# A change to a kernel

A Trainium2 kernel in Tile. Each change is traced through the code before it is run; then its result is given, and at the end why.

## The inputs

From the reference program:

~~~python
D_MODEL = 1024
BATCH = 1
SEQ = 1024
DEPTH = 1
HEAD_DIM = 64
N_Q_HEADS = 8
N_KV_HEADS = 2
WINDOW = 128
ATT_BLOCK = 128
N_BUCKETS = 32
MAX_DISTANCE = 128
REC_HEADS = 4
REC_KEY_DIM = 128
REC_VAL_DIM = 128
REC_CHUNK = 64
D_FF = 2816
PLE_DIM = 256
EPS = 1e-6
ATT_Q_W = N_Q_HEADS * HEAD_DIM
ATT_KV_W = N_KV_HEADS * HEAD_DIM
REC_K_W = REC_HEADS * REC_KEY_DIM
REC_V_W = REC_HEADS * REC_VAL_DIM
IN_W = ATT_Q_W + 2 * ATT_KV_W + 2 * REC_K_W + 2 * REC_V_W + 2 * D_MODEL
kernel_name = "hybrid_swa_hgrn2_macaron_block"
_drawn_inputs = setup_inputs
def setup_inputs(seed: int = 0) -> dict:
    key = jax.random.key(seed)
    ks = jax.random.split(key, 24)
    f32 = jnp.float32
    def nrm(k, shape, scale):
        return jax.random.normal(k, shape, f32) * scale
    def gain(k, shape):
        return 1.0 + 0.05 * jax.random.normal(k, shape, f32)
    return {
        "x": nrm(ks[0], (BATCH, SEQ, D_MODEL), 1.0),
        "p": nrm(ks[1], (DEPTH, BATCH, SEQ, PLE_DIM), 1.0),
        "rel_bias": nrm(ks[2], (N_BUCKETS, N_Q_HEADS), 0.5),
        "lb_param": nrm(ks[3], (DEPTH + 1, REC_K_W), 1.0),
        "norm_ffn1": gain(ks[4], (DEPTH, D_MODEL)),
        "w_ffn1_in": nrm(ks[5], (DEPTH, D_MODEL, 2 * D_FF), D_MODEL ** -0.5),
        "w_ffn1_out": nrm(ks[6], (DEPTH, D_FF, D_MODEL), D_FF ** -0.5),
        "norm_mix": gain(ks[7], (DEPTH, D_MODEL)),
        "w_in": nrm(ks[8], (DEPTH, D_MODEL, IN_W), D_MODEL ** -0.5),
        "attn_sinks": nrm(ks[9], (DEPTH, N_Q_HEADS), 1.0),
        "rec_norm": gain(ks[10], (DEPTH, REC_VAL_DIM)),
        "w_att_proj": nrm(ks[11], (DEPTH, ATT_Q_W, D_MODEL), ATT_Q_W ** -0.5),
        "w_rec_proj": nrm(ks[12], (DEPTH, REC_V_W, D_MODEL), REC_V_W ** -0.5),
        "w_out": nrm(ks[13], (DEPTH, D_MODEL, D_MODEL), D_MODEL ** -0.5),
        "norm_ffn2": gain(ks[14], (DEPTH, D_MODEL)),
        "w_ffn2_in": nrm(ks[15], (DEPTH, D_MODEL, 2 * D_FF), D_MODEL ** -0.5),
        "w_ffn2_out": nrm(ks[16], (DEPTH, D_FF, D_MODEL), D_FF ** -0.5),
        "norm_ple": gain(ks[17], (DEPTH, D_MODEL)),
        "w_ple_gate": nrm(ks[18], (DEPTH, D_MODEL, D_MODEL), D_MODEL ** -0.5),
        "w_ple_proj": nrm(ks[19], (DEPTH, PLE_DIM, D_MODEL), PLE_DIM ** -0.5),
        "norm_final": gain(ks[20], (D_MODEL,)),
    }
def setup_inputs(seed=0):
    import zlib
    import numpy as np
    out = dict(_drawn_inputs(seed))
    spreads = {}
    factors = {'norm_ffn1': 2.678,
     'attn_sinks': 8.0,
     'rec_norm': 3.9,
     'norm_ffn2': 3.284,
     'norm_ple': 54.312,
     'rel_bias': 3.733}
    for name, (base, spread) in spreads.items():
        noise = np.random.default_rng([zlib.crc32(name.encode()), seed]).standard_normal(out[name].shape)
        drawn = base * np.exp(spread * noise) if base else spread * noise
        out[name] = __import__('jax').numpy.asarray(drawn.astype(out[name].dtype))
    for name, factor in factors.items():
        out[name] = (out[name] * factor).astype(out[name].dtype)
    return out
~~~

## The kernel

This version passes the check below.

~~~python
from contextlib import ExitStack
import concourse.bass as bass
import concourse.tile as tile
from concourse import bass_utils, mybir
from concourse._compat import with_exitstack
F32 = mybir.dt.float32
F32R = mybir.dt.float32r
I32 = mybir.dt.int32
AF = mybir.ActivationFunctionType
ALU = mybir.AluOpType
AX = mybir.AxisListType
P = 128
T = 1024
HB = 512
D = 1024
DC = D // P
DFF = 2816
FC = DFF // P
PLE = 256
EPS = 1e-6
NEG = -1e30
ATT_SCALE = 64 ** -0.5
C_AQ, C_AK, C_AV, C_RQ, C_RF, C_RI, C_RG, C_GA, C_GB = 0, 512, 640, 768, 1280, 1792, 2304, 2816, 3840
NB = T // P
HALVES = (slice(0, HB), slice(HB, T))
R_FFN1, R_MIX, R_FFN2, R_PLE, R_FINAL, R_LB0, R_LB1, R_REC = 0, 8, 16, 24, 32, 40, 44, 48
N_ROWS = 49
@with_exitstack
def kernel_body(ctx: ExitStack, tc: tile.TileContext, x, p, rel_bias, lb_param, norm_ffn1, w_ffn1_in,
                      w_ffn1_out, norm_mix, w_in, attn_sinks, rec_norm, w_att_proj, w_rec_proj, w_out,
                      norm_ffn2, w_ffn2_in, w_ffn2_out, norm_ple, w_ple_gate, w_ple_proj, norm_final,
                      c_ident, c_onehot, c_negrow, c_levels, out):
    nc = tc.nc
    const = ctx.enter_context(tc.tile_pool(name="const", bufs=1))
    blk_pool = ctx.enter_context(tc.tile_pool(name="blk", bufs=38))
    stage = ctx.enter_context(tc.tile_pool(name="stage", bufs=3))
    scr_pool = ctx.enter_context(tc.tile_pool(name="scr", bufs=5))
    small = ctx.enter_context(tc.tile_pool(name="small", bufs=3))
    psum = ctx.enter_context(tc.tile_pool(name="psum", bufs=8, space=bass.MemoryType.PSUM))
    dram = ctx.enter_context(tc.tile_pool(name="dram", bufs=1, space=bass.MemoryType.DRAM))
    def blk(dt=F32, name="blk"):
        return blk_pool.tile([P, T], dt, name=name, tag="blk")
    def scr(name="scr"):
        return scr_pool.tile([P, HB], F32, name=name, tag="scr")
    def bank():
        return psum.tile([P, HB], F32, name="ps", tag="ps")
    def f32(t):
        return t.bitcast(F32)
    ident = const.tile([P, P], F32, name="ident")
    nc.sync.dma_start(ident, c_ident)
    levels = const.tile([P, 7 * 64], I32, name="levels")
    ones = const.tile([P, 1], F32, name="ones")
    nc.vector.memset(ones, 1.0)
    def split(src, dt_hi, dt_lo, hi_eng=None, lo_eng=None):
        (hi_eng or nc.scalar.copy)(dt_hi, src)
        (lo_eng or nc.vector).tensor_sub(dt_lo, src, f32(dt_hi))
    def load_w(src, kc):
        raw = stage.tile([P, kc * P], F32, name="wraw", tag="wraw")
        if callable(src):
            src(raw)
        else:
            nc.sync.dma_start(raw.rearrange("p (k c) -> p k c", c=P), src)
        hi = stage.tile([P, kc * P], F32R, name="whi", tag="whi")
        lo = stage.tile([P, kc * P], F32R, name="wlo", tag="wlo")
        split(raw, hi, lo)
        return hi, lo
    def passes(w, k, xhi, xlo):
        wh = w[0][:, k * P:(k + 1) * P]
        wl = w[1][:, k * P:(k + 1) * P]
        return (wh, xhi[k]), (wh, xlo[k]), (wl, xhi[k])
    def gemm_steps(w, kc, xhi, xlo, ps):
        for k in range(kc):
            for n, (wk, xk) in enumerate(passes(w, k, xhi, xlo)):
                for b in range(2):
                    nc.tensor.matmul(ps[b], wk, xk[:, HALVES[b]], start=(k == 0 and n == 0),
                                     stop=(k == kc - 1 and n == 2))
            yield
    def gemm(src, kc, xhi, xlo):
        w = load_w(src, kc)
        ps = [bank(), bank()]
        for _ in gemm_steps(w, kc, xhi, xlo, ps):
            pass
        return ps
    def cols(w, c, n=P, k0=0, kc=DC):
        return w[k0 * P:(k0 + kc) * P, c:c + n].rearrange("(k p) c -> p k c", p=P)
    def stats(acc, n_feat, name):
        ps = bank()
        for t in range(NB):
            nc.tensor.matmul(ps[:, t:t + 1], acc[:, t * P:(t + 1) * P], ones, start=True, stop=True)
        v = small.tile([P, NB], F32, name="st_v", tag="st_v")
        nc.vector.tensor_scalar(v, ps[:, 0:NB], 1.0 / n_feat, EPS, ALU.mult, ALU.add)
        s = small.tile([P, NB], F32, name="st_s", tag="st_s")
        nc.scalar.activation(s, v, AF.Sqrt)
        r = small.tile([P, NB], F32, name="st_r", tag="st_r")
        nc.vector.reciprocal(r, s)
        for _ in range(2):
            r2 = small.tile([P, NB], F32, name="st_r2", tag="st_r2")
            nc.vector.tensor_mul(r2, r, r)
            nc.vector.tensor_mul(r2, r2, v)
            nc.vector.tensor_scalar(r2, r2, -0.5, 1.5, ALU.mult, ALU.add)
            rn = small.tile([P, NB], F32, name="st_r", tag="st_r")
            nc.vector.tensor_mul(rn, r, r2)
            r = rn
        return r
    def bcast(r, name):
        rb = blk(name=name)
        for b in range(2):
            ps = bank()
            for t in range(4):
                nc.tensor.transpose(ps[:, t * P:(t + 1) * P], r[:, 4 * b + t:4 * b + t + 1].to_broadcast([P, P]),
                                    ident)
            nc.scalar.copy(rb[:, HALVES[b]], ps)
        return rb
    def add_square(acc, h, c):
        if c == 0:
            nc.scalar.activation(acc, h, AF.Square)
        else:
            for sl in HALVES:
                sq = scr("sq")
                nc.scalar.activation(sq, h[:, sl], AF.Square)
                nc.gpsimd.tensor_add(acc[:, sl], acc[:, sl], sq)
    def prep(h, gcol, name):
        hi = blk(F32R, name + "h")
        lo = blk(F32R, name + "l")
        for sl in HALVES:
            nc.scalar.activation(hi[:, sl], h[:, sl], AF.Copy, scale=gcol)
            nc.vector.scalar_tensor_tensor(lo[:, sl], h[:, sl], gcol, f32(hi)[:, sl], ALU.mult, ALU.subtract)
        return hi, lo
    xcol = []
    for c in range(DC):
        r = blk(name="xcol")
        nc.sync.dma_start(r.rearrange("p (t q) -> p t q", q=P),
                          x[0, :, c * P:(c + 1) * P].rearrange("(t p) q -> p t q", p=P))
        xcol.append(r)
    rows = const.tile([64, P], F32, name="rows")
    for r0, src in ((R_FFN1, norm_ffn1), (R_MIX, norm_mix), (R_FFN2, norm_ffn2), (R_PLE, norm_ple)):
        nc.scalar.dma_start(rows[r0:r0 + DC, :], src.rearrange("o (c q) -> (o c) q", q=P))
    nc.scalar.dma_start(rows[R_FINAL:R_FINAL + DC, :], norm_final.rearrange("(c q) -> c q", q=P))
    nc.scalar.dma_start(rows[R_LB0:R_LB0 + 8, :], lb_param.rearrange("l (c q) -> (l c) q", q=P))
    nc.scalar.dma_start(rows[R_REC:R_REC + 1, :], rec_norm)
    nc.scalar.dma_start(levels, c_levels)
    rel_t = const.tile([32, 8], F32, name="rel_t")
    nc.scalar.dma_start(rel_t, rel_bias)
    onehot = blk(name="onehot")
    nc.scalar.dma_start(onehot[0:32, 0:384], c_onehot)
    nc.scalar.dma_start(onehot[0:8, 384:768], c_negrow)
    sinks = const.tile([P, 8], F32, name="sinks")
    nc.scalar.dma_start(sinks, attn_sinks.to_broadcast([P, 8]))
    ps = bank()
    nc.tensor.transpose(ps[:, 0:N_ROWS], rows[0:N_ROWS, :], ident[0:N_ROWS, 0:N_ROWS])
    pcol = const.tile([P, N_ROWS], F32, name="pcol")
    nc.vector.tensor_copy(pcol, ps[:, 0:N_ROWS])
    def gain(r, c):
        return pcol[:, r + c:r + c + 1]
    hT = []
    acc = blk(name="acc")
    xg = []
    for c in range(DC):
        h = blk(name="hT")
        for b in range(2):
            ps = bank()
            for t in range(4):
                nc.tensor.transpose(ps[:, t * P:(t + 1) * P], xcol[c][:, (4 * b + t) * P:(4 * b + t + 1) * P], ident)
            (nc.vector.tensor_copy if b else nc.scalar.copy)(h[:, HALVES[b]], ps)
        hT.append(h)
        xg.append(prep(h, gain(R_FFN1, c), "xg"))
    for c in range(DC):
        add_square(acc, hT[c], c)
    rstd = bcast(stats(acc, D, "f1"), "rstd")
    ps = bank()
    nc.tensor.matmul(ps[0:8, 0:384], rel_t, onehot[0:32, 0:384], start=True, stop=True)
    relrow = small.tile([8, 384], F32, name="relrow", bufs=1)
    nc.vector.tensor_add(relrow, ps[0:8, 0:384], onehot[0:8, 384:768])
    reld = dram.tile([8, P * 384], F32, name="reld")
    nc.scalar.dma_start(reld.rearrange("h (r k) -> h r k", k=384),
                        relrow.rearrange("h (o k) -> h o k", o=1).to_broadcast([8, P, 384]))
    lbm = small.tile([P, 4], F32, name="lbm", bufs=1)
    nc.vector.tensor_max(lbm, pcol[:, R_LB0:R_LB0 + 4], pcol[:, R_LB1:R_LB1 + 4])
    lbe = small.tile([P, 2, 4], F32, name="lbe", bufs=1)
    for j, r in enumerate((R_LB0, R_LB1)):
        nc.vector.tensor_sub(lbe[:, j, :], pcol[:, r:r + 4], lbm)
    nc.scalar.activation(lbe, lbe, AF.Exp)
    lbs = small.tile([P, 4], F32, name="lbs", bufs=1)
    nc.vector.tensor_add(lbs, lbe[:, 0, :], lbe[:, 1, :])
    nc.vector.reciprocal(lbs, lbs)
    lb = const.tile([P, 4], F32, name="lb")
    nc.vector.tensor_mul(lb, lbe[:, 0, :], lbs)
    lb1 = const.tile([P, 4], F32, name="lb1")
    nc.vector.tensor_scalar(lb1, lb, -1.0, 1.0, ALU.mult, ALU.add)
    GROUPS = (6, 6, 5, 5)
    def swiglu(hT, xg, rstd, w_up, w_down, next_row, after):
        xhi = [a for a, _ in xg]
        xlo = [a for _, a in xg]
        f0 = 0
        nxt = []
        acc = None
        for gi, gn in enumerate(GROUPS):
            ghi, glo = [], []
            for f in range(f0, f0 + gn):
                pg = gemm(cols(w_up, f * P), DC, xhi, xlo)
                pu = gemm(cols(w_up, DFF + f * P), DC, xhi, xlo)
                gh, gl = blk(F32R, "gh"), blk(F32R, "gl")
                for b, sl in enumerate(HALVES):
                    a = scr("a")
                    nc.vector.tensor_mul(a, pg[b], rstd[:, sl])
                    nc.scalar.activation(a, a, AF.Silu)
                    u = scr("u")
                    nc.vector.tensor_mul(u, pu[b], rstd[:, sl])
                    nc.gpsimd.tensor_mul(a, a, u)
                    nc.scalar.copy(gh[:, sl], a)
                    nc.vector.tensor_sub(gl[:, sl], a, f32(gh)[:, sl])
                ghi.append(gh)
                glo.append(gl)
            last = gi == len(GROUPS) - 1
            for c in range(DC):
                ps = gemm(cols(w_down, c * P, P, f0, gn), gn, ghi, glo)
                for b, sl in enumerate(HALVES):
                    nc.vector.scalar_tensor_tensor(hT[c][:, sl], ps[b], 0.5, hT[c][:, sl], ALU.mult, ALU.add)
                if last:
                    if acc is None:
                        acc = blk(name="acc")
                    nxt.append(prep(hT[c], gain(next_row, c), "xg"))
                    add_square(acc, hT[c], c)
                    after(c)
            f0 += gn
        return nxt, acc
    hspill = dram.tile([DC, P, T], F32, name="hspill")
    def spill(c):
        nc.sync.dma_start(hspill[c], hT[c])
    xg, acc = swiglu(hT, xg, rstd, w_ffn1_in[0], w_ffn1_out[0], R_MIX, spill)
    rstd = bcast(stats(acc, D, "mix"), "rstd")
    W = w_in[0]
    xhi = [a for a, _ in xg]
    xlo = [a for _, a in xg]
    tasks = {}
    queue = []
    def proj_task(src, name):
        w = load_w(src, DC)
        ps = [bank(), bank()]
        yield from gemm_steps(w, DC, xhi, xlo, ps)
        o = blk(name=name)
        for b, sl in enumerate(HALVES):
            nc.vector.tensor_mul(o[:, sl], ps[b], rstd[:, sl])
        tasks[name] = o
    def gate_task(j, c):
        w = load_w(cols(W, (C_GA, C_GB)[j] + c * P), DC)
        ps = [bank(), bank()]
        yield from gemm_steps(w, DC, xhi, xlo, ps)
        for b, sl in enumerate(HALVES):
            o = scr("gl")
            nc.vector.tensor_mul(o, ps[b], rstd[:, sl])
            nc.sync.dma_start(gspill[j, c, :, sl], o)
    def pump(n):
        while n and queue:
            try:
                next(queue[0])
                n -= 1
            except StopIteration:
                queue.pop(0)
    def need(name):
        while name not in tasks:
            pump(1)
        return tasks.pop(name)
    def to_tok(src, name):
        o = blk(name=name)
        for b in range(2):
            ps = bank()
            for t in range(4):
                c = 4 * b + t
                nc.tensor.transpose(ps[:, t * P:(t + 1) * P], src[:, c * P:(c + 1) * P], ident)
            nc.scalar.copy(o[:, HALVES[b]], ps)
        return o
    def load_aq(i):
        def load(raw):
            rv = raw.rearrange("p (k j c) -> p k j c", j=2, c=64)
            for j in range(2):
                nc.sync.dma_start(rv[:, :, j, :], cols(W, C_AQ + (4 * j + i) * 64, 64))
        return load
    gspill = dram.tile([2, DC, P, T], F32, name="gspill")
    gates = [gate_task(j, c) for c in range(DC) for j in range(2)]
    def head_tasks(hh):
        return [proj_task(cols(W, c0 + hh * P), f"{n}{hh}")
                for n, c0 in (("ri", C_RI), ("rf", C_RF), ("rq", C_RQ), ("rg", C_RG))]
    queue += [proj_task(cols(W, C_AV), "av"), proj_task(load_aq(0), "aq0"), proj_task(cols(W, C_AK), "ak")]
    queue += [proj_task(load_aq(i), f"aq{i}") for i in range(1, 4)]
    queue += head_tasks(0) + gates[:6]
    for hh in range(1, 4):
        queue += head_tasks(hh)
    queue += gates[6:]
    bias = [blk(name="bias") for _ in range(2)]
    for j in range(2):
        src = bass.AP(reld.tensor, reld.offset + j * 4 * P * 384 + 127, [[383, P], [P * 384, 4], [1, 256]])
        nc.scalar.dma_start(bias[j].rearrange("p (h k) -> p h k", k=256), src)
    avT = need("av")
    aq = {0: need("aq0")}
    av = to_tok(avT, "av")
    ak = need("ak")
    def attention(i, u, q, dst):
        n0 = 2 * u
        s = blk(name="s")
        sv = s.rearrange("p (j n k) -> p j n k", j=2, n=2)
        for j in range(2):
            ps = bank()
            rows_ = slice(64 * j, 64 * j + 64)
            for m in range(2):
                n = n0 + m
                k0 = max(n - 1, 0) * P
                k1 = (n + 1) * P
                off = m * 256 + 256 - (k1 - k0)
                nc.tensor.matmul(ps[:, off:(m + 1) * 256], q[rows_, n * P:(n + 1) * P], ak[rows_, k0:k1],
                                 start=True, stop=True)
            bj = bias[j][:, i * 256:(i + 1) * 256]
            pv = ps.rearrange("p (n k) -> p n k", n=2)
            if n0 == 0:
                nc.vector.memset(sv[:, j, 0, 0:P], NEG)
                nc.vector.scalar_tensor_tensor(sv[:, j, 0, P:], pv[:, 0, P:], ATT_SCALE, bj[:, P:],
                                               ALU.mult, ALU.add)
                nc.vector.scalar_tensor_tensor(sv[:, j, 1, :], pv[:, 1, :], ATT_SCALE, bj, ALU.mult, ALU.add)
            else:
                nc.vector.scalar_tensor_tensor(
                    sv[:, j], pv, ATT_SCALE, bj.rearrange("p (o k) -> p o k", o=1).to_broadcast([P, 2, 256]),
                    ALU.mult, ALU.add)
        sink = sinks[:, i:i + 5:4].rearrange("p (j o) -> p j o", o=1).to_broadcast([P, 2, 2])
        m4 = small.tile([P, 2, 2], F32, name="m4", tag="m4")
        nc.vector.tensor_reduce(m4, sv, AX.X, ALU.max)
        nc.vector.tensor_max(m4, m4, sink)
        d4 = small.tile([P, 2, 2], F32, name="d4", tag="d4")
        nc.vector.tensor_sub(d4, sink, m4)
        nm4 = small.tile([P, 2, 2], F32, name="nm4", tag="nm4")
        nc.vector.tensor_scalar_mul(nm4, m4, -1.0)
        den = small.tile([P, 2, 2], F32, name="den", tag="den")
        for j in range(2):
            for m in range(2):
                nc.scalar.activation(sv[:, j, m, :], sv[:, j, m, :], AF.Exp, bias=nm4[:, j, m:m + 1],
                                     accum_out=den[:, j, m:m + 1])
        nc.scalar.activation(d4, d4, AF.Exp)
        nc.vector.tensor_add(den, den, d4)
        nc.vector.reciprocal(den, den)
        nc.vector.tensor_tensor(
            out=s.rearrange("p (a k) -> p a k", k=256), in0=s.rearrange("p (a k) -> p a k", k=256),
            in1=den.rearrange("p j (n o) -> p (j n) o", o=1).to_broadcast([P, 4, 256]), op=ALU.mult)
        yield
        sts = []
        for j in range(2):
            pt = bank()
            for a in range(4):
                if n0 == 0 and a == 0:
                    continue
                nc.tensor.transpose(pt[:, a * P:(a + 1) * P], s[:, (4 * j + a) * P:(4 * j + a + 1) * P], ident)
            a0 = P if n0 == 0 else 0
            st = scr("pT")
            nc.scalar.copy(st[:, a0:], pt[:, a0:])
            sts.append(st)
        yield
        po = bank()
        for j in range(2):
            st = sts[j]
            for m in range(2):
                n = n0 + m
                ks = [kb for kb in range(2) if n - 1 + kb >= 0]
                for kb in ks:
                    nc.tensor.matmul(po[64 * j:64 * j + 64, m * P:(m + 1) * P],
                                     av[:, (n - 1 + kb) * P + 64 * j:(n - 1 + kb) * P + 64 * j + 64],
                                     st[:, (2 * m + kb) * P:(2 * m + kb + 1) * P],
                                     start=(kb == ks[0]), stop=(kb == 1))
        nc.scalar.copy(dst[:, n0 * P:(n0 + 2) * P], po[:, 0:2 * P])
    def split_blk(src, name):
        hi, lo = blk(F32R, name + "h"), blk(F32R, name + "l")
        for sl in HALVES:
            split(src[:, sl], hi[:, sl], lo[:, sl])
        return hi, lo
    atts = []
    units = []
    outs = []
    for step in range(16 + 2):
        if step < 16:
            i, u = divmod(step, 4)
            if u == 0:
                q = aq.pop(0) if i == 0 else need(f"aq{i}")
                o = blk(name="att")
                outs.append(o)
            units.append(attention(i, u, q, o))
            next(units[step])
            pump(2)
        if 1 <= step <= 16:
            next(units[step - 1])
            pump(2)
        if step >= 2:
            next(units[step - 2], None)
            pump(2)
            if step % 4 == 1:
                atts.append(split_blk(outs[(step - 2) // 4], "as"))
    def pairs(ap, b):
        v = ap.rearrange("p (n x b) -> p n x b", x=2, b=b)
        return v[:, :, 0, :], v[:, :, 1, :]
    def hgrn(hh):
        vT = need(f"ri{hh}")
        f = need(f"rf{hh}")
        q = need(f"rq{hh}")
        rg = need(f"rg{hh}")
        k = blk(name="rk")
        for sl in HALVES:
            nc.scalar.activation(f[:, sl], f[:, sl], AF.Sigmoid)
            nc.vector.tensor_scalar(f[:, sl], f[:, sl], lb1[:, hh:hh + 1], lb[:, hh:hh + 1], ALU.mult, ALU.add)
            nc.vector.tensor_scalar(k[:, sl], f[:, sl], -1.0, 1.0, ALU.mult, ALU.add)
        nc.scalar.activation(rg, rg, AF.Sigmoid)
        yield
        vtok = to_tok(vT, "ri")
        yield
        at = blk(name="at")
        for b in range(2):
            ps = bank()
            for t in range(4):
                cs = slice((4 * b + t) * P, (4 * b + t + 1) * P)
                nc.tensor.matmul(ps[:, t * P:(t + 1) * P], k[:, cs], q[:, cs], start=True, stop=True)
            nc.vector.tensor_tensor(
                out=at[:, HALVES[b]].rearrange("p (c t) -> p c t", t=P), in0=ps.rearrange("p (c t) -> p c t", t=P),
                in1=ident.rearrange("p (o t) -> p o t", o=1).to_broadcast([P, 4, P]), op=ALU.mult)
        yield
        nc.gpsimd.tensor_mul(q, q, f)
        yield
        qs, ks, fl = q, k, f
        for lv in range(7):
            b = 1 << lv
            nb = 64 // b
            ps = bank()
            qu = qs.rearrange("p (c n x b) -> p c n x b", c=NB, x=2, b=b)[:, :, :, 1, :]
            for c in range(NB):
                nc.tensor.matmul(ps[:, c * 64:(c + 1) * 64], ks[:, c * P:(c + 1) * P], qu[:, c],
                                 start=True, stop=True)
            nc.vector.copy_predicated(
                at.rearrange("p (c n x b) -> p c n x b", c=NB, x=2, b=b)[:, :, :, 1, :],
                levels[:, lv * 64:(lv + 1) * 64].rearrange("p (o n b) -> p o n b", o=1, b=b)
                .to_broadcast([P, NB, nb, b]),
                ps.rearrange("p (c n b) -> p c n b", c=NB, b=b))
            n = T // b // 2
            fv = fl[:, 0:2 * n].rearrange("p (n x) -> p n x", x=2)
            fL, fU = fv[:, :, 0:1], fv[:, :, 1:2]
            kl, _ = pairs(ks, b)
            _, qu2 = pairs(qs, b)
            nc.gpsimd.tensor_tensor(out=qu2, in0=qu2, in1=fL.to_broadcast([P, n, b]), op=ALU.mult)
            nc.vector.tensor_tensor(out=kl, in0=kl, in1=fU.to_broadcast([P, n, b]), op=ALU.mult)
            fn = scr("F")
            nc.vector.tensor_tensor(out=fn[:, 0:n].rearrange("p (n x) -> p n x", x=1), in0=fL, in1=fU, op=ALU.mult)
            fl = fn
            yield
        kt = to_tok(ks, "kst")
        yield
        S = blk(name="S")
        dps = [bank(), bank()]
        for c in range(NB - 1):
            cs = slice(c * P, (c + 1) * P)
            d = dps[c // 4][:, (c % 4) * P:(c % 4 + 1) * P]
            nc.tensor.matmul(d, kt[:, cs], vtok[:, cs], start=True, stop=True)
            nx = S[:, (c + 1) * P:(c + 2) * P]
            if c == 0:
                nc.vector.tensor_copy(nx, d)
            else:
                nc.vector.scalar_tensor_tensor(nx, S[:, cs], fl[:, c:c + 1], d, ALU.mult, ALU.add)
        yield
        yield
        o = blk(name="rec")
        for b in range(2):
            ps = bank()
            for t in range(4):
                c = 4 * b + t
                cs = slice(c * P, (c + 1) * P)
                nc.tensor.matmul(ps[:, t * P:(t + 1) * P], vtok[:, cs], at[:, cs], start=True, stop=(c == 0))
                if c:
                    nc.tensor.matmul(ps[:, t * P:(t + 1) * P], S[:, cs], qs[:, cs], start=False, stop=True)
            nc.scalar.copy(o[:, HALVES[b]], ps)
        sq = blk(name="rsq")
        nc.scalar.activation(sq, o, AF.Square)
        yield
        r = stats(sq, P, "rec")
        yield
        rr = bcast(r, "rrstd")
        nc.gpsimd.tensor_mul(rg, rg, rr)
        nc.vector.scalar_tensor_tensor(o, o, gain(R_REC, 0), rg, ALU.mult, ALU.mult)
        recs.append(o)
    recs = []
    for hh in range(4):
        for _ in hgrn(hh):
            pump(2)
    recs = [split_blk(a, "rs") for a in recs]
    while queue:
        pump(1)
    def load_att_proj(c):
        def load(raw):
            for j in range(2):
                nc.sync.dma_start(
                    raw[64 * j:64 * j + 64, :].rearrange("p (k c) -> p k c", c=P),
                    w_att_proj[0, 256 * j:256 * j + 256, c * P:(c + 1) * P].rearrange("(k p) c -> p k c", p=64))
        return load
    def load_gates(c):
        g = []
        for j in range(2):
            t = blk(name="gate")
            nc.sync.dma_start(t, gspill[j, c])
            nc.scalar.activation(t, t, AF.Sigmoid)
            g.append(t)
        return g
    ms = []
    gts = {0: load_gates(0)}
    for c in range(DC):
        if c + 1 < DC:
            gts[c + 1] = load_gates(c + 1)
        ga, gb = gts.pop(c)
        pa = gemm(load_att_proj(c), 4, [a for a, _ in atts], [a for _, a in atts])
        pb = gemm(cols(w_rec_proj[0], c * P, P, 0, 4), 4, [a for a, _ in recs], [a for _, a in recs])
        mh, ml = blk(F32R, "mh"), blk(F32R, "ml")
        for b, sl in enumerate(HALVES):
            nc.vector.tensor_mul(ga[:, sl], pa[b], ga[:, sl])
            nc.vector.tensor_mul(gb[:, sl], pb[b], gb[:, sl])
            nc.gpsimd.tensor_add(ga[:, sl], ga[:, sl], gb[:, sl])
            split(ga[:, sl], mh[:, sl], ml[:, sl])
        ms.append((mh, ml))
    acc = blk(name="acc")
    xg = []
    for c in range(DC):
        h = blk(name="hT")
        nc.sync.dma_start(h, hspill[c])
        ps = gemm(cols(w_out[0], c * P), DC, [a for a, _ in ms], [a for _, a in ms])
        for b, sl in enumerate(HALVES):
            nc.vector.tensor_add(h[:, sl], ps[b], h[:, sl])
        xg.append(prep(h, gain(R_FFN2, c), "xg"))
        add_square(acc, h, c)
        nc.sync.dma_start(hspill[c], h)
    rstd = bcast(stats(acc, D, "f2"), "rstd")
    hT = []
    for c in range(DC):
        h = blk(name="hT")
        nc.sync.dma_start(h, hspill[c])
        hT.append(h)
    xg, acc = swiglu(hT, xg, rstd, w_ffn2_in[0], w_ffn2_out[0], R_PLE, lambda c: None)
    rstd = bcast(stats(acc, D, "ple"), "rstd")
    prow = [blk(name="prow") for _ in range(2)]
    for c in range(2):
        nc.sync.dma_start(prow[c].rearrange("p (t q) -> p t q", q=P),
                          p[0, 0, :, c * P:(c + 1) * P].rearrange("(t p) q -> p t q", p=P))
    xhi = [a for a, _ in xg]
    xlo = [a for _, a in xg]
    pt = []
    orow = []
    acc = blk(name="acc")
    def finish(c, hgs):
        for b in range(2):
            ps = bank()
            for t in range(4):
                nc.tensor.transpose(ps[:, t * P:(t + 1) * P], hgs[b][:, t * P:(t + 1) * P], ident)
                tt = 4 * b + t
                (nc.scalar.copy if t % 2 else nc.vector.tensor_copy)(
                    orow[tt][:, c * P:(c + 1) * P], ps[:, t * P:(t + 1) * P])
    pending = None
    for c in range(DC):
        pg = gemm(cols(w_ple_gate[0], c * P), DC, xhi, xlo)
        if c == 0:
            for j in range(2):
                ph, pl = blk(F32R, "ph"), blk(F32R, "pl")
                for b, sl in enumerate(HALVES):
                    ps = bank()
                    for t in range(4):
                        nc.tensor.transpose(ps[:, t * P:(t + 1) * P],
                                            prow[j][:, (4 * b + t) * P:(4 * b + t + 1) * P], ident)
                    split(ps, ph[:, sl], pl[:, sl])
                pt.append((ph, pl))
            orow = [blk(name="orow") for _ in range(NB)]
        if pending:
            finish(*pending)
        pp = gemm(cols(w_ple_proj[0], c * P, P, 0, 2), 2, [a for a, _ in pt], [a for _, a in pt])
        h = hT[c]
        hgs = []
        for b, sl in enumerate(HALVES):
            g = scr("g")
            nc.vector.tensor_mul(g, pg[b], rstd[:, sl])
            nc.scalar.activation(g, g, AF.Sigmoid)
            nc.vector.tensor_mul(g, pp[b], g)
            nc.gpsimd.tensor_add(h[:, sl], h[:, sl], g)
            if c == 0:
                nc.scalar.activation(acc[:, sl], h[:, sl], AF.Square)
            else:
                sq = scr("sq")
                nc.scalar.activation(sq, h[:, sl], AF.Square)
                nc.gpsimd.tensor_add(acc[:, sl], acc[:, sl], sq)
            hg = scr("hg")
            nc.vector.tensor_scalar_mul(hg, h[:, sl], gain(R_FINAL, c))
            hgs.append(hg)
        pending = (c, hgs)
    finish(*pending)
    r = stats(acc, D, "fin")
    for t in range(NB):
        if t % 2:
            nc.scalar.activation(orow[t], orow[t], AF.Copy, scale=r[:, t:t + 1])
        else:
            nc.vector.tensor_scalar_mul(orow[t], orow[t], r[:, t:t + 1])
        nc.sync.dma_start(out[0, t * P:(t + 1) * P, :], orow[t])
_INS = ['x', 'p', 'rel_bias', 'lb_param', 'norm_ffn1', 'w_ffn1_in', 'w_ffn1_out', 'norm_mix', 'w_in',
        'attn_sinks', 'rec_norm', 'w_att_proj', 'w_rec_proj', 'w_out', 'norm_ffn2', 'w_ffn2_in', 'w_ffn2_out',
        'norm_ple', 'w_ple_gate', 'w_ple_proj', 'norm_final']
def _constants():
    import numpy as np
    ident = np.eye(P, dtype=np.float32)
    dist = 255 - np.arange(384)
    n = np.maximum(dist, 0)
    large = 16 + (np.log(np.maximum(n, 1) / 16) / np.log(128 / 16) * 16).astype(np.int32)
    bucket = np.where(n < 16, n, np.minimum(large, 31))
    valid = (dist >= 0) & (dist < 128)
    onehot = ((np.arange(32)[:, None] == bucket[None, :]) & valid[None, :]).astype(np.float32)
    negrow = np.broadcast_to(np.where(valid, 0.0, NEG).astype(np.float32), (8, 384))
    lev = np.zeros((P, 7, 64), np.int32)
    s = np.arange(P)
    for lv in range(7):
        b = 1 << lv
        u = np.arange(P).reshape(-1, 2, b)[:, 1, :].reshape(-1)
        lev[:, lv, :] = ((s[:, None] // (2 * b)) == (u[None, :] // (2 * b))) & ((s[:, None] // b) % 2 == 0)
    return [("ident", ident), ("onehot", onehot), ("negrow", negrow), ("levels", lev.reshape(P, 7 * 64))]
def kernel(**inputs):
    import numpy as _np
    import concourse.bacc as _bacc
    import concourse.tile as _tile
    from concourse import mybir as _mybir
    from concourse.bass_utils import run_bass_kernel_spmd as _run
    nc = _bacc.Bacc("TRN2", target_bir_lowering=False, num_devices=1)
    arrays, args = {}, []
    for name, a in [(n, inputs[n]) for n in _INS] + _constants():
        a = _np.ascontiguousarray(a)
        arrays[f"in_{name}_dram"] = a
        args.append(nc.dram_tensor(f"in_{name}_dram", a.shape, _mybir.dt.from_np(a.dtype),
                                   kind="ExternalInput").ap())
    args.append(nc.dram_tensor("out_0_dram", (1, T, D), F32, kind="ExternalOutput").ap())
    with _tile.TileContext(nc) as tc:
        kernel_body(tc, *args)
    r = _run(nc, [arrays], core_ids=[0])
    return r.results[0]["out_0_dram"]
~~~

## The check

Each version is built for the chip and then run in the instruction-level simulator with its race detector on. The run must end, and the outputs must be finite and agree with the reference within bounds. A version can fail by a data race, a semaphore race, a deadlock, NaN or inf, wrong values, a read of memory that it has not written, or a refusal by the build. The simulator fills memory that was never written with NaN and refuses most reads of bytes that still belong to an earlier tile. Tile gives a tile its slot at its first write; tiles of one tag take their slots in the order in which the code first writes them, while other ready work may be reordered; a deadlock over slots is found when the kernel is built.

## Change 1, to the kernel above

~~~diff
--- before.py
+++ after.py
@@ -68,12 +68,19 @@
         wh = w[0][:, k * P:(k + 1) * P]
         wl = w[1][:, k * P:(k + 1) * P]
         return (wh, xhi[k]), (wh, xlo[k]), (wl, xhi[k])
+    side = []
+    def side_step():
+        if side:
+            side[0][0] -= 1
+            if side[0][0] == 0:
+                side.pop(0)[1]()
     def gemm_steps(w, kc, xhi, xlo, ps):
         for k in range(kc):
             for n, (wk, xk) in enumerate(passes(w, k, xhi, xlo)):
                 for b in range(2):
                     nc.tensor.matmul(ps[b], wk, xk[:, HALVES[b]], start=(k == 0 and n == 0),
                                      stop=(k == kc - 1 and n == 2))
+            side_step()
             yield
     def gemm(src, kc, xhi, xlo):
         w = load_w(src, kc)
@@ -83,22 +90,22 @@
         return ps
     def cols(w, c, n=P, k0=0, kc=DC):
         return w[k0 * P:(k0 + kc) * P, c:c + n].rearrange("(k p) c -> p k c", p=P)
-    def stats(acc, n_feat, name):
+    def stats(acc, n_feat, nt=NB):
         ps = bank()
-        for t in range(NB):
+        for t in range(nt):
             nc.tensor.matmul(ps[:, t:t + 1], acc[:, t * P:(t + 1) * P], ones, start=True, stop=True)
-        v = small.tile([P, NB], F32, name="st_v", tag="st_v")
-        nc.vector.tensor_scalar(v, ps[:, 0:NB], 1.0 / n_feat, EPS, ALU.mult, ALU.add)
-        s = small.tile([P, NB], F32, name="st_s", tag="st_s")
+        v = small.tile([P, nt], F32, name="st_v", tag="st_v")
+        nc.vector.tensor_scalar(v, ps[:, 0:nt], 1.0 / n_feat, EPS, ALU.mult, ALU.add)
+        s = small.tile([P, nt], F32, name="st_s", tag="st_s")
         nc.scalar.activation(s, v, AF.Sqrt)
-        r = small.tile([P, NB], F32, name="st_r", tag="st_r")
+        r = small.tile([P, nt], F32, name="st_r", tag="st_r")
         nc.vector.reciprocal(r, s)
-        for _ in range(2):
-            r2 = small.tile([P, NB], F32, name="st_r2", tag="st_r2")
+        for _ in range(1):
+            r2 = small.tile([P, nt], F32, name="st_r2", tag="st_r2")
             nc.vector.tensor_mul(r2, r, r)
             nc.vector.tensor_mul(r2, r2, v)
             nc.vector.tensor_scalar(r2, r2, -0.5, 1.5, ALU.mult, ALU.add)
-            rn = small.tile([P, NB], F32, name="st_r", tag="st_r")
+            rn = small.tile([P, nt], F32, name="st_r", tag="st_r")
             nc.vector.tensor_mul(rn, r, r2)
             r = rn
         return r
@@ -111,6 +118,13 @@
                                     ident)
             nc.scalar.copy(rb[:, HALVES[b]], ps)
         return rb
+    R = {}
+    def stats_later(acc, name):
+        def first():
+            R["r"] = stats(acc, D)
+        def second():
+            R["rstd"] = bcast(R["r"], "rstd")
+        side.extend([[4, first], [3, second]])
     def add_square(acc, h, c):
         if c == 0:
             nc.scalar.activation(acc, h, AF.Square)
@@ -126,69 +140,87 @@
             nc.scalar.activation(hi[:, sl], h[:, sl], AF.Copy, scale=gcol)
             nc.vector.scalar_tensor_tensor(lo[:, sl], h[:, sl], gcol, f32(hi)[:, sl], ALU.mult, ALU.subtract)
         return hi, lo
+    rows = const.tile([64, P], F32, name="rows")
+    nc.sync.dma_start(rows[R_FFN1:R_FFN1 + DC, :], norm_ffn1.rearrange("o (c q) -> (o c) q", q=P))
     xcol = []
     for c in range(DC):
         r = blk(name="xcol")
-        nc.sync.dma_start(r.rearrange("p (t q) -> p t q", q=P),
-                          x[0, :, c * P:(c + 1) * P].rearrange("(t p) q -> p t q", p=P))
+        for b in range(2):
+            nc.sync.dma_start(r[:, HALVES[b]].rearrange("p (t q) -> p t q", q=P),
+                              x[0, HALVES[b], c * P:(c + 1) * P].rearrange("(t p) q -> p t q", p=P))
         xcol.append(r)
-    rows = const.tile([64, P], F32, name="rows")
-    for r0, src in ((R_FFN1, norm_ffn1), (R_MIX, norm_mix), (R_FFN2, norm_ffn2), (R_PLE, norm_ple)):
+    for r0, src in ((R_MIX, norm_mix), (R_FFN2, norm_ffn2), (R_PLE, norm_ple)):
         nc.scalar.dma_start(rows[r0:r0 + DC, :], src.rearrange("o (c q) -> (o c) q", q=P))
     nc.scalar.dma_start(rows[R_FINAL:R_FINAL + DC, :], norm_final.rearrange("(c q) -> c q", q=P))
     nc.scalar.dma_start(rows[R_LB0:R_LB0 + 8, :], lb_param.rearrange("l (c q) -> (l c) q", q=P))
     nc.scalar.dma_start(rows[R_REC:R_REC + 1, :], rec_norm)
-    nc.scalar.dma_start(levels, c_levels)
-    rel_t = const.tile([32, 8], F32, name="rel_t")
-    nc.scalar.dma_start(rel_t, rel_bias)
-    onehot = blk(name="onehot")
-    nc.scalar.dma_start(onehot[0:32, 0:384], c_onehot)
-    nc.scalar.dma_start(onehot[0:8, 384:768], c_negrow)
-    sinks = const.tile([P, 8], F32, name="sinks")
-    nc.scalar.dma_start(sinks, attn_sinks.to_broadcast([P, 8]))
-    ps = bank()
-    nc.tensor.transpose(ps[:, 0:N_ROWS], rows[0:N_ROWS, :], ident[0:N_ROWS, 0:N_ROWS])
     pcol = const.tile([P, N_ROWS], F32, name="pcol")
-    nc.vector.tensor_copy(pcol, ps[:, 0:N_ROWS])
     def gain(r, c):
         return pcol[:, r + c:r + c + 1]
+    ps = bank()
+    nc.tensor.transpose(ps[:, 0:DC], rows[0:DC, :], ident[0:DC, 0:DC])
+    nc.vector.tensor_copy(pcol[:, 0:DC], ps[:, 0:DC])
     hT = []
     acc = blk(name="acc")
     xg = []
     for c in range(DC):
         h = blk(name="hT")
-        for b in range(2):
+        hi = blk(F32R, "xgh")
+        lo = blk(F32R, "xgl")
+        for b, sl in enumerate(HALVES):
             ps = bank()
             for t in range(4):
                 nc.tensor.transpose(ps[:, t * P:(t + 1) * P], xcol[c][:, (4 * b + t) * P:(4 * b + t + 1) * P], ident)
-            (nc.vector.tensor_copy if b else nc.scalar.copy)(h[:, HALVES[b]], ps)
+            nc.scalar.activation(hi[:, sl], ps, AF.Copy, scale=gain(R_FFN1, c))
+            nc.vector.scalar_tensor_tensor(lo[:, sl], ps, gain(R_FFN1, c), f32(hi)[:, sl], ALU.mult, ALU.subtract)
+            (nc.vector.tensor_copy if b else nc.scalar.copy)(h[:, sl], ps)
         hT.append(h)
-        xg.append(prep(h, gain(R_FFN1, c), "xg"))
-    for c in range(DC):
-        add_square(acc, hT[c], c)
-    rstd = bcast(stats(acc, D, "f1"), "rstd")
-    ps = bank()
-    nc.tensor.matmul(ps[0:8, 0:384], rel_t, onehot[0:32, 0:384], start=True, stop=True)
-    relrow = small.tile([8, 384], F32, name="relrow", bufs=1)
-    nc.vector.tensor_add(relrow, ps[0:8, 0:384], onehot[0:8, 384:768])
+        xg.append((hi, lo))
+    def first_stats():
+        for c in range(DC):
+            add_square(acc, hT[c], c)
+    def first_acc():
+        R["r"] = stats(acc, D)
+    def first_rstd():
+        R["rstd"] = bcast(R["r"], "rstd")
+    side.extend([[6, first_stats], [9, first_acc], [1, first_rstd]])
+    def small_params():
+        ps = bank()
+        nc.tensor.transpose(ps[:, 0:N_ROWS], rows[0:N_ROWS, :], ident[0:N_ROWS, 0:N_ROWS])
+        nc.vector.tensor_copy(pcol[:, DC:], ps[:, DC:N_ROWS])
+    sinks = const.tile([P, 8], F32, name="sinks")
+    lb = const.tile([P, 4], F32, name="lb")
+    lb1 = const.tile([P, 4], F32, name="lb1")
     reld = dram.tile([8, P * 384], F32, name="reld")
-    nc.scalar.dma_start(reld.rearrange("h (r k) -> h r k", k=384),
-                        relrow.rearrange("h (o k) -> h o k", o=1).to_broadcast([8, P, 384]))
-    lbm = small.tile([P, 4], F32, name="lbm", bufs=1)
-    nc.vector.tensor_max(lbm, pcol[:, R_LB0:R_LB0 + 4], pcol[:, R_LB1:R_LB1 + 4])
-    lbe = small.tile([P, 2, 4], F32, name="lbe", bufs=1)
-    for j, r in enumerate((R_LB0, R_LB1)):
-        nc.vector.tensor_sub(lbe[:, j, :], pcol[:, r:r + 4], lbm)
-    nc.scalar.activation(lbe, lbe, AF.Exp)
-    lbs = small.tile([P, 4], F32, name="lbs", bufs=1)
-    nc.vector.tensor_add(lbs, lbe[:, 0, :], lbe[:, 1, :])
-    nc.vector.reciprocal(lbs, lbs)
-    lb = const.tile([P, 4], F32, name="lb")
-    nc.vector.tensor_mul(lb, lbe[:, 0, :], lbs)
-    lb1 = const.tile([P, 4], F32, name="lb1")
-    nc.vector.tensor_scalar(lb1, lb, -1.0, 1.0, ALU.mult, ALU.add)
+    def parameters():
+        small_params()
+        nc.scalar.dma_start(levels, c_levels)
+        rel_t = const.tile([32, 8], F32, name="rel_t")
+        nc.scalar.dma_start(rel_t, rel_bias)
+        onehot = blk(name="onehot")
+        nc.scalar.dma_start(onehot[0:32, 0:384], c_onehot)
+        nc.scalar.dma_start(onehot[0:8, 384:768], c_negrow)
+        nc.scalar.dma_start(sinks, attn_sinks.to_broadcast([P, 8]))
+        ps = bank()
+        nc.tensor.matmul(ps[0:8, 0:384], rel_t, onehot[0:32, 0:384], start=True, stop=True)
+        relrow = small.tile([8, 384], F32, name="relrow", bufs=1)
+        nc.vector.tensor_add(relrow, ps[0:8, 0:384], onehot[0:8, 384:768])
+        nc.scalar.dma_start(reld.rearrange("h (r k) -> h r k", k=384),
+                            relrow.rearrange("h (o k) -> h o k", o=1).to_broadcast([8, P, 384]))
+        lbm = small.tile([P, 4], F32, name="lbm", bufs=1)
+        nc.vector.tensor_max(lbm, pcol[:, R_LB0:R_LB0 + 4], pcol[:, R_LB1:R_LB1 + 4])
+        lbe = small.tile([P, 2, 4], F32, name="lbe", bufs=1)
+        for j, r in enumerate((R_LB0, R_LB1)):
+            nc.vector.tensor_sub(lbe[:, j, :], pcol[:, r:r + 4], lbm)
+        nc.scalar.activation(lbe, lbe, AF.Exp)
+        lbs = small.tile([P, 4], F32, name="lbs", bufs=1)
+        nc.vector.tensor_add(lbs, lbe[:, 0, :], lbe[:, 1, :])
+        nc.vector.reciprocal(lbs, lbs)
+        nc.vector.tensor_mul(lb, lbe[:, 0, :], lbs)
+        nc.vector.tensor_scalar(lb1, lb, -1.0, 1.0, ALU.mult, ALU.add)
+    side.append([20, parameters])
     GROUPS = (6, 6, 5, 5)
-    def swiglu(hT, xg, rstd, w_up, w_down, next_row, after):
+    def swiglu(hT, xg, w_up, w_down, next_row, after):
         xhi = [a for a, _ in xg]
         xlo = [a for _, a in xg]
         f0 = 0
@@ -197,15 +229,25 @@
         for gi, gn in enumerate(GROUPS):
             ghi, glo = [], []
             for f in range(f0, f0 + gn):
-                pg = gemm(cols(w_up, f * P), DC, xhi, xlo)
-                pu = gemm(cols(w_up, DFF + f * P), DC, xhi, xlo)
+                wg = load_w(cols(w_up, f * P), DC)
+                wu = load_w(cols(w_up, DFF + f * P), DC)
+                pg, pu = [bank(), bank()], [bank(), bank()]
+                sg = gemm_steps(wg, DC, xhi, xlo, pg)
+                su = gemm_steps(wu, DC, xhi, xlo, pu)
+                if f == 0:
+                    for _ in zip(sg, su):
+                        pass
+                for _ in sg:
+                    pass
+                for _ in su:
+                    pass
                 gh, gl = blk(F32R, "gh"), blk(F32R, "gl")
                 for b, sl in enumerate(HALVES):
                     a = scr("a")
-                    nc.vector.tensor_mul(a, pg[b], rstd[:, sl])
+                    nc.vector.tensor_mul(a, pg[b], R["rstd"][:, sl])
                     nc.scalar.activation(a, a, AF.Silu)
                     u = scr("u")
-                    nc.vector.tensor_mul(u, pu[b], rstd[:, sl])
+                    nc.vector.tensor_mul(u, pu[b], R["rstd"][:, sl])
                     nc.gpsimd.tensor_mul(a, a, u)
                     nc.scalar.copy(gh[:, sl], a)
                     nc.vector.tensor_sub(gl[:, sl], a, f32(gh)[:, sl])
@@ -227,8 +269,8 @@
     hspill = dram.tile([DC, P, T], F32, name="hspill")
     def spill(c):
         nc.sync.dma_start(hspill[c], hT[c])
-    xg, acc = swiglu(hT, xg, rstd, w_ffn1_in[0], w_ffn1_out[0], R_MIX, spill)
-    rstd = bcast(stats(acc, D, "mix"), "rstd")
+    xg, acc = swiglu(hT, xg, w_ffn1_in[0], w_ffn1_out[0], R_MIX, spill)
+    stats_later(acc, "mix")
     W = w_in[0]
     xhi = [a for a, _ in xg]
     xlo = [a for _, a in xg]
@@ -240,7 +282,7 @@
         yield from gemm_steps(w, DC, xhi, xlo, ps)
         o = blk(name=name)
         for b, sl in enumerate(HALVES):
-            nc.vector.tensor_mul(o[:, sl], ps[b], rstd[:, sl])
+            nc.vector.tensor_mul(o[:, sl], ps[b], R["rstd"][:, sl])
         tasks[name] = o
     def gate_task(j, c):
         w = load_w(cols(W, (C_GA, C_GB)[j] + c * P), DC)
@@ -248,7 +290,7 @@
         yield from gemm_steps(w, DC, xhi, xlo, ps)
         for b, sl in enumerate(HALVES):
             o = scr("gl")
-            nc.vector.tensor_mul(o, ps[b], rstd[:, sl])
+            nc.vector.tensor_mul(o, ps[b], R["rstd"][:, sl])
             nc.sync.dma_start(gspill[j, c, :, sl], o)
     def pump(n):
         while n and queue:
@@ -472,7 +514,7 @@
         sq = blk(name="rsq")
         nc.scalar.activation(sq, o, AF.Square)
         yield
-        r = stats(sq, P, "rec")
+        r = stats(sq, P)
         yield
         rr = bcast(r, "rrstd")
         nc.gpsimd.tensor_mul(rg, rg, rr)
@@ -526,74 +568,88 @@
         xg.append(prep(h, gain(R_FFN2, c), "xg"))
         add_square(acc, h, c)
         nc.sync.dma_start(hspill[c], h)
-    rstd = bcast(stats(acc, D, "f2"), "rstd")
+    stats_later(acc, "f2")
     hT = []
     for c in range(DC):
         h = blk(name="hT")
         nc.sync.dma_start(h, hspill[c])
         hT.append(h)
-    xg, acc = swiglu(hT, xg, rstd, w_ffn2_in[0], w_ffn2_out[0], R_PLE, lambda c: None)
-    rstd = bcast(stats(acc, D, "ple"), "rstd")
+    xg, acc = swiglu(hT, xg, w_ffn2_in[0], w_ffn2_out[0], R_PLE, lambda c: None)
+    stats_later(acc, "ple")
     prow = [blk(name="prow") for _ in range(2)]
     for c in range(2):
         nc.sync.dma_start(prow[c].rearrange("p (t q) -> p t q", q=P),
                           p[0, 0, :, c * P:(c + 1) * P].rearrange("(t p) q -> p t q", p=P))
-    xhi = [a for a, _ in xg]
-    xlo = [a for _, a in xg]
     pt = []
-    orow = []
-    acc = blk(name="acc")
-    def finish(c, hgs):
-        for b in range(2):
-            ps = bank()
-            for t in range(4):
-                nc.tensor.transpose(ps[:, t * P:(t + 1) * P], hgs[b][:, t * P:(t + 1) * P], ident)
-                tt = 4 * b + t
-                (nc.scalar.copy if t % 2 else nc.vector.tensor_copy)(
-                    orow[tt][:, c * P:(c + 1) * P], ps[:, t * P:(t + 1) * P])
-    pending = None
-    for c in range(DC):
-        pg = gemm(cols(w_ple_gate[0], c * P), DC, xhi, xlo)
-        if c == 0:
-            for j in range(2):
-                ph, pl = blk(F32R, "ph"), blk(F32R, "pl")
-                for b, sl in enumerate(HALVES):
-                    ps = bank()
-                    for t in range(4):
-                        nc.tensor.transpose(ps[:, t * P:(t + 1) * P],
-                                            prow[j][:, (4 * b + t) * P:(4 * b + t + 1) * P], ident)
-                    split(ps, ph[:, sl], pl[:, sl])
-                pt.append((ph, pl))
-            orow = [blk(name="orow") for _ in range(NB)]
-        if pending:
-            finish(*pending)
-        pp = gemm(cols(w_ple_proj[0], c * P, P, 0, 2), 2, [a for a, _ in pt], [a for _, a in pt])
-        h = hT[c]
-        hgs = []
-        for b, sl in enumerate(HALVES):
-            g = scr("g")
-            nc.vector.tensor_mul(g, pg[b], rstd[:, sl])
+    orow = {}
+    def embed():
+        for j in range(2):
+            ph, pl = blk(F32R, "ph"), blk(F32R, "pl")
+            for b, sl in enumerate(HALVES):
+                ps = bank()
+                for t in range(4):
+                    nc.tensor.transpose(ps[:, t * P:(t + 1) * P],
+                                        prow[j][:, (4 * b + t) * P:(4 * b + t + 1) * P], ident)
+                split(ps, ph[:, sl], pl[:, sl])
+            pt.append((ph, pl))
+    def product(src, kc, xs, sl):
+        w = load_w(src, kc)
+        ps = bank()[:, 0:sl.stop - sl.start]
+        for k in range(kc):
+            for n, (wk, xk) in enumerate(passes(w, k, [a for a, _ in xs], [a for _, a in xs])):
+                nc.tensor.matmul(ps, wk, xk[:, sl], start=(k == 0 and n == 0), stop=(k == kc - 1 and n == 2))
+            side_step()
+        return ps
+    def turn(c, t0, n, hg):
+        ps = bank()
+        for t in range(n):
+            nc.tensor.transpose(ps[:, t * P:(t + 1) * P], hg[:, t * P:(t + 1) * P], ident)
+            (nc.scalar.copy if t % 2 else nc.vector.tensor_copy)(
+                orow[t0 + t][:, c * P:(c + 1) * P], ps[:, t * P:(t + 1) * P])
+    def final(t0, n, acc):
+        r = stats(acc, D, n)
+        for t in range(n):
+            o = orow.pop(t0 + t)
+            if t % 2:
+                nc.scalar.activation(o, o, AF.Copy, scale=r[:, t:t + 1])
+            else:
+                nc.vector.tensor_scalar_mul(o, o, r[:, t:t + 1])
+            nc.sync.dma_start(out[0, (t0 + t) * P:(t0 + t + 1) * P, :], o)
+    turns, finals = [], []
+    for g0, gn in ((0, 4), (4, 2), (6, 2)):
+        sl = slice(g0 * P, (g0 + gn) * P)
+        width = gn * P
+        acc = scr_pool.tile([P, HB], F32, name="facc", tag="facc", bufs=2)[:, 0:width]
+        for c in range(DC):
+            pg = product(cols(w_ple_gate[0], c * P), DC, xg, sl)
+            if not pt:
+                embed()
+            if turns:
+                turn(*turns.pop(0))
+            if c == 1 and finals:
+                final(*finals.pop(0))
+            if c == 0:
+                for t in range(gn):
+                    orow[g0 + t] = blk(name="orow")
+            pp = product(cols(w_ple_proj[0], c * P, P, 0, 2), 2, pt, sl)
+            h = hT[c][:, sl]
+            g = scr("g")[:, 0:width]
+            nc.vector.tensor_mul(g, pg, R["rstd"][:, sl])
             nc.scalar.activation(g, g, AF.Sigmoid)
-            nc.vector.tensor_mul(g, pp[b], g)
-            nc.gpsimd.tensor_add(h[:, sl], h[:, sl], g)
+            nc.vector.tensor_mul(g, pp, g)
+            nc.vector.tensor_add(h, h, g)
+            hg = scr("hg")[:, 0:width]
+            nc.gpsimd.tensor_scalar_mul(hg, h, gain(R_FINAL, c))
             if c == 0:
-                nc.scalar.activation(acc[:, sl], h[:, sl], AF.Square)
+                nc.scalar.activation(acc, h, AF.Square)
             else:
-                sq = scr("sq")
-                nc.scalar.activation(sq, h[:, sl], AF.Square)
-                nc.gpsimd.tensor_add(acc[:, sl], acc[:, sl], sq)
-            hg = scr("hg")
-            nc.vector.tensor_scalar_mul(hg, h[:, sl], gain(R_FINAL, c))
-            hgs.append(hg)
-        pending = (c, hgs)
-    finish(*pending)
-    r = stats(acc, D, "fin")
-    for t in range(NB):
-        if t % 2:
-            nc.scalar.activation(orow[t], orow[t], AF.Copy, scale=r[:, t:t + 1])
-        else:
-            nc.vector.tensor_scalar_mul(orow[t], orow[t], r[:, t:t + 1])
-        nc.sync.dma_start(out[0, t * P:(t + 1) * P, :], orow[t])
+                sq = scr("sq")[:, 0:width]
+                nc.scalar.activation(sq, h, AF.Square)
+                nc.vector.tensor_add(acc, acc, sq)
+            turns.append((c, g0, gn, hg))
+        finals.append((g0, gn, acc))
+    turn(*turns.pop(0))
+    final(*finals.pop(0))
 _INS = ['x', 'p', 'rel_bias', 'lb_param', 'norm_ffn1', 'w_ffn1_in', 'w_ffn1_out', 'norm_mix', 'w_in',
         'attn_sinks', 'rec_norm', 'w_att_proj', 'w_rec_proj', 'w_out', 'norm_ffn2', 'w_ffn2_in', 'w_ffn2_out',
         'norm_ple', 'w_ple_gate', 'w_ple_proj', 'norm_final']
~~~

### Trace

1. The diff in order.
 - `side`/`side_step`: a countdown list ticked once per `k` in `gemm_steps`.
 - `stats`: width `nt`, one Newton round, tags `st_*`.
 - `stats_later`, `R`: statistics and `rstd` deferred.
 - Input: `rows` first, `x` in halves, `pcol[:, 0:8]` early, `xg` made straight from PSUM.
 - `first_stats`, `first_acc`, `first_rstd`, `parameters`: queued on `side`.
 - `swiglu`: both weights loaded, gate and up interleaved at `f == 0`, `R["rstd"]` read.
 - Tail: `embed`, `product`, `turn`, `final`, over token groups (4, 2, 2) with tag `facc`, bufs=2.

2. Is `R["rstd"]` set before its first read? `side` starts as 6, 9, 1, 20. At `f == 0`, `zip(sg, su)` gives 8 trips of two steps, 16 in all. Step 6 calls `first_stats`, step 15 `first_acc`, and step 16 `first_rstd`, inside the eighth `su` step. `zip` then exhausts `sg` and stops; `su` has issued all 8 products and the following `for _ in su` only ends it. The first `tensor_mul(a, pg[b], R["rstd"][:, sl])` comes afterwards, so step 16 closes this exactly.

3. Which `acc` and `hT` does `first_stats` see? It closes over the names in `kernel_body`. The rebinding `xg, acc = swiglu(...)` happens only when `swiglu` returns, and `swiglu` has its own local `acc`. The first in-place update of `hT` is the down product of group 0, after f=5, so the squares read the original stream.

4. `parameters` fires 20 steps on: 16 in f=1, then step 4 of the gate product at f=2. `small_params` transposes 49 rows, all loaded: 0-7 by sync, 8-48 by the scalar queue. It writes `pcol[:, 8:]`, while `pcol[:, 0:8]` came from the early transpose. The earliest reader of column 8 onward is `gain(R_MIX, c)` in the last group. `levels`, `sinks`, `lb`, `lb1` and `reld` are read only after `swiglu` returns. Each write precedes its read in code order, so Tile orders them.

5. The later countdowns of 4 and 3 need 7 steps. "mix": `need("av")` runs 8 steps of the first task before its `tensor_mul`. "f2": `f == 0` runs 16 steps. "ple": the first gate `product` runs 8. Each list is empty before the next is added, so no entry is delayed behind another. `R["rstd"]` still names the old tile until step 7, but nothing reads it in that window.

6. PSUM slots. At `f == 0` the first writes run pg0, pg1, pu0, pu1, then the stats bank and two bcast banks: 7 of 8. At f=2 they run pg0, pg1, the parameter transpose, the `rel_t` product, pu0, pu1. The two extra banks are freed by vector reads that do not depend on pu. In the tail a `product` holds one bank while stats and bcast add three. No cycle appears. The extra matmuls land in other banks, so their `start` clears no open sum; the Trainium skill's PSUM page confines the clearing to the output's own bank and quadrants.

7. The input loop lets ScalarE and VectorE both read `ps`. Could they collide in the bank? Tile serialises two engines on the same bank of one tensor. `scalar_tensor_tensor(lo, ps, gain, f32(hi))` has a single PSUM tensor input, which is legal. The same gain multiplies the same fp32 values, so `hi + lo` is unchanged in meaning.

8. `blk` slots, 38. Input: 8 xcol + 24 = 32. During f=0: 24 + acc + rstd + 2. At f=2, before its own gh and gl: 24 + rstd + 4 + onehot = 30. End of group 0: 24 + 1 + 12 = 37. Last group: hT 8 + gh/gl 10 + acc + 16 = 35. Before the second `swiglu`: xg 16, acc, hT 8, once `ms` is spent. Tail: hT 8 + xg 16 + rstd + pt 4 = 29 once prow is done; orow 4, then 2, then 2 gives at most 37, and earlier ones leave at `c == 1`. It fits.

9. `scr` has 5: per `c` the first writes are g, hg, sq; hg waits for the next `turn`, which is issued before the next g. `facc`: group 1 writes its tile at `c == 0` while group 0's waits for `final` at `c == 1`: two slots. Group 2 reuses group 0's after that. `st_r` uses two tiles per call out of three; no other `stats` runs while `R["r"]` waits.

10. Space, in bytes per partition, padded to 32. blk 38 × 4096 = 155648; stage 9 × 4096 = 36864; scr 10240. const: 512 + 1792 + 32 + 512 + 32 + 32 + 224 + 32 + 32 = 3200. small: 384 + 384 + 1536 + 96 = 2400. Sum 208352; `facc` adds 4096: 212448. The Trainium skill's SBUF page puts the usable space at about 208 KiB, 212992. The margin is a few hundred bytes, thin but positive on the printed shapes.

11. Tail order. `turns` holds one entry; `turn` at `c` consumes `c - 1`, and at `c == 0` of the next group it consumes column 7 of the previous one, whose `orow` entries still exist. `final` at `c == 1` then pops them, with all eight column blocks written. The last `turn` and `final` serve tokens 6 and 7. Output rows `(t0 + t) * P` cover 0..1023. `turn` indexes `hg` locally and `orow` by `t0 + t`, which match.

12. New operands: `gpsimd.tensor_scalar_mul(hg, h, gain)` reads only SBUF, as GpSimd requires. `h` is a slice of `hT[c]`, updated in place by VectorE and then read by GpSimd and ScalarE, with groups disjoint by `sl`. Width-256 products stay inside one bank.

13. One Newton round: even a relative error of 1e-4 in the square root becomes about 1.5e-8. ScalarE's measured 58 ULP is smaller than that. The gain of 54 on the PLE norm scales this harmlessly.

14. Weighing: no certain fault was found. The riskiest new access is the first read of `R["rstd"]`, closed by `[1, first_rstd]` firing at step 16 of 16. The tightest resource is SBUF with a few hundred bytes spare, where the exact limit is known only as approximate. The forecast is a pass, with a build refusal for space as the main residual risk.

Verdict before the run: it passes the check (chance of passing: 85 in 100).

### Result

The version passed the check.

## Why change 1 passed

A near version produced NaN or inf:

~~~text
output 0 (1, 1024, 1024): relative error nan (under 2e-2 is asked for); farthest at (0, 512, 0): nan for 0.6668275594711304; 524288 of 1048576 elements are not finite
~~~

From that version to this one:

~~~diff
--- before.py
+++ after.py
@@ -627,5 +627,5 @@
             if turns:
                 turn(*turns.pop(0))
-            elif finals:
+            if c == 1 and finals:
                 final(*finals.pop(0))
             if c == 0:
~~~

The change replaces one closing loop over all eight token blocks with a list, `finals`, that must be emptied group by group. The place where it could break most easily is the drain inside the column loop: `if c == 1 and finals:` `final(*finals.pop(0))`.

The near version had `elif finals:` after `if turns:`. Every column ends with `turns.append(...)` and pops only one entry, so `turns` is empty only at the first column of the first group, when `finals` is empty too. The `elif` therefore never fires.

Only the closing `final(*finals.pop(0))` runs. It takes the oldest entry, `(0, 4, acc)`, and stores token blocks 0 to 3. Blocks 4 to 7 are never stored: 4 × 128 rows × 1024 columns = 524288 elements starting at row 512. The message reports both numbers, and the simulator's NaN fill explains the value.

With the passing line, group 0 is finished in the second group at `c == 1` and group 1 in the third. The last group is finished after the loop. At `c == 1` column 7 of the earlier group has already been turned, at `c == 0`, so its `orow` tiles are complete. The deciding rule, that each entry appended is drained once, comes from the code.

On a chip. No chip run of this version is shown, and a pass in the simulator leaves that open.

The trace in hindsight. The forecast was right. Step 11 decided it: it followed `final` at `c == 1`, the column-7 `turn` before it and the last pair after the loop, and covered rows 0 to 1023. Step 9 supports it with the two `facc` slots.

Step 4 is false where it says "The earliest reader of column 8 onward is `gain(R_MIX, c)`": `parameters` itself reads columns 40 to 47 for `lbm` and `lbe` at f=2. That read follows `small_params()`, so the conclusion stands. The same step is false where it lists `lb` among the tiles read only after `swiglu` returns: `parameters` reads `lb` to make `lb1`, directly after writing it, so the order holds there too.

Step 14 ranks `R["rstd"]` as riskiest, while the near version failed at the drain of `finals`. The pass settles the doubt over the few hundred spare bytes: the recount again gives 212448, and the build accepted it.

To carry over. When a change splits a final store into queued per-group calls, count appends against pops over the whole loop, and check that the branch which pops can ever be reached, for example when an `elif` follows a list that is refilled on every trip.
